# A change to a kernel

A Trainium2 kernel in Tile. Each change is traced through the code before it is run; then its result is given, and at the end why.

## The inputs

From the reference program:

~~~python
D_MODEL = 2048
BATCH = 1
SEQ = 512
DEPTH = 1
MIX_WIDTH = D_MODEL
MLA_WIDTH = D_MODEL // 2
HGRN_WIDTH = MIX_WIDTH - MLA_WIDTH
MLA_HEADS = 8
MLA_V_DIM = MLA_WIDTH // MLA_HEADS
MLA_NOPE_DIM = 128
MLA_ROPE_DIM = 64
MLA_Q_RANK = D_MODEL // 4
MLA_KV_RANK = D_MODEL // 8
ROPE_BASE = 10000.0
Q_BLOCK = 128
HGRN_HEADS = 8
HGRN_KEY_DIM = 128
HGRN_VAL_DIM = HGRN_WIDTH // HGRN_HEADS
HGRN_QK_WIDTH = HGRN_HEADS * HGRN_KEY_DIM
HGRN_CHUNK = 64
D_FF = 4 * D_MODEL
NORM_EPS = 1e-6
N_MOD = 6
IN_WIDTH = MLA_Q_RANK + MLA_KV_RANK + MLA_ROPE_DIM + 3 * HGRN_QK_WIDTH + 2 * HGRN_WIDTH
kernel_name = "hymba_mla_hgrn2_adaln_encoder_layer"
_drawn_inputs = setup_inputs
def setup_inputs(seed: int = 0) -> dict:
    key = jax.random.key(seed)
    ks = jax.random.split(key, 24)
    f32 = jnp.float32
    def nrm(k, shape, fan_in, s=1.0):
        return jax.random.normal(k, shape, f32) * (s * fan_in ** -0.5)
    def gain(k, shape):
        return 1.0 + 0.05 * jax.random.normal(k, shape, f32)
    offs = jax.random.randint(ks[2], (BATCH, 1), 0, 1024, dtype=jnp.int32)
    positions = (jnp.arange(SEQ, dtype=jnp.int32)[None, :] + offs).astype(jnp.int32)
    return {
        "x": jax.random.normal(ks[0], (BATCH, SEQ, D_MODEL), f32),
        "c": jax.random.normal(ks[1], (BATCH, D_MODEL), f32),
        "positions": positions,
        "w_mod": nrm(ks[3], (DEPTH, D_MODEL, N_MOD * D_MODEL), D_MODEL, 0.5),
        "b_mod": 0.01 * jax.random.normal(ks[4], (DEPTH, N_MOD * D_MODEL), f32),
        "pre_mix_g": gain(ks[5], (DEPTH, D_MODEL)),
        "post_mix_g": gain(ks[6], (DEPTH, D_MODEL)),
        "pre_mlp_g": gain(ks[7], (DEPTH, D_MODEL)),
        "post_mlp_g": gain(ks[8], (DEPTH, D_MODEL)),
        "w_in": nrm(ks[9], (DEPTH, D_MODEL, IN_WIDTH), D_MODEL),
        "q_norm_g": gain(ks[10], (DEPTH, MLA_Q_RANK)),
        "kv_norm_g": gain(ks[11], (DEPTH, MLA_KV_RANK)),
        "w_uq": nrm(ks[12], (DEPTH, MLA_Q_RANK, MLA_HEADS * (MLA_NOPE_DIM + MLA_ROPE_DIM)), MLA_Q_RANK),
        "w_ukv": nrm(ks[13], (DEPTH, MLA_KV_RANK, MLA_HEADS * (MLA_NOPE_DIM + MLA_V_DIM)), MLA_KV_RANK),
        "hgrn_norm_g": gain(ks[14], (DEPTH, HGRN_VAL_DIM)),
        "hgrn_lb_logits_fwd": 0.1 * jax.random.normal(ks[15], (DEPTH + 1, HGRN_QK_WIDTH), f32),
        "hgrn_lb_logits_bwd": 0.1 * jax.random.normal(ks[16], (DEPTH + 1, HGRN_QK_WIDTH), f32),
        "w_out": nrm(ks[17], (DEPTH, MIX_WIDTH, D_MODEL), MIX_WIDTH),
        "w_up": nrm(ks[18], (DEPTH, D_MODEL, D_FF), D_MODEL),
        "w_down": nrm(ks[19], (DEPTH, D_FF, D_MODEL), D_FF),
    }
def setup_inputs(seed=0):
    import zlib
    import numpy as np
    out = dict(_drawn_inputs(seed))
    spreads = {}
    factors = {'b_mod': 3.315,
     'post_mix_g': 3.703,
     'pre_mlp_g': 3.606,
     'post_mlp_g': 3.915,
     'q_norm_g': 8.0,
     'kv_norm_g': 8.0,
     'hgrn_norm_g': 17.537,
     'hgrn_lb_logits_fwd': 3.898,
     'hgrn_lb_logits_bwd': 4.306}
    for name, (base, spread) in spreads.items():
        noise = np.random.default_rng([zlib.crc32(name.encode()), seed]).standard_normal(out[name].shape)
        drawn = base * np.exp(spread * noise) if base else spread * noise
        out[name] = __import__('jax').numpy.asarray(drawn.astype(out[name].dtype))
    for name, factor in factors.items():
        out[name] = (out[name] * factor).astype(out[name].dtype)
    return out
~~~

## The kernel

This version passes the check below. Parts that the changes do not touch are left out, as marked.

~~~python
from contextlib import ExitStack
import numpy as np
import concourse.bass as bass
import concourse.tile as tile
from concourse import mybir
from concourse.masks import make_identity
from concourse._compat import with_exitstack
F32 = mybir.dt.float32
F32R = mybir.dt.float32r
I32 = mybir.dt.int32
U8 = mybir.dt.uint8
AF = mybir.ActivationFunctionType
ALU = mybir.AluOpType
AX = mybir.AxisListType
PSUM = bass.MemoryType.PSUM
DRAM = bass.MemoryType.DRAM
P = 128
S = 512
NT = S // P
D = 2048
KD = D // P
FF = 8192
HEADS = 8
EPS = 1e-6
O_Q, O_KV, O_HQ, O_FF, O_FB, O_HI, O_HG = 0, 512, 832, 1856, 2880, 3904, 4928
SM_SCALE = 192.0 ** -0.5
LEVELS = [1, 2, 4, 8, 16, 32, 64]
MAGIC = 12582912.0
PRI = 35
def _pieces(value, n):
    out, rest = [], np.float64(value)
    for _ in range(n):
        p = np.array([rest], np.float32)
        p.view(np.uint32)[:] &= np.uint32(0xFFFFF000)
        out.append(float(p[0]))
        rest = rest - np.float64(p[0])
    return out
@with_exitstack
def encoder_layer(ctx: ExitStack, tc: tile.TileContext, a, out):
    nc = tc.nc
    def pool(name, bufs=1, **kw):
        return tc.tile_pool(name=name, bufs=bufs, reuse_waits="tile", **kw)
    def ap(t, off, dims):
        return bass.AP(t.tensor, t.offset + off, [list(t.ap[0])] + [list(d) for d in dims])
    const = ctx.enter_context(pool("const"))
    stream = ctx.enter_context(pool("stream", 3))
    small = ctx.enter_context(pool("small", 2))
    banks = {}
    def psum(n_mm, n_sd):
        if banks:
            banks["ctx"].close()
        banks["ctx"] = ExitStack()
        banks["mm"] = banks["ctx"].enter_context(pool("mm", n_mm, space=PSUM))
        banks["sd"] = banks["ctx"].enter_context(pool("sd", n_sd, space=PSUM))
    psum(2, 2)
    ctx.callback(lambda: banks["ctx"].close())
    dram = ctx.enter_context(pool("dram", space=DRAM))
    x_d = a["x"][0]
    w_mod, w_in, w_uq, w_ukv = a["w_mod"][0], a["w_in"][0], a["w_uq"][0], a["w_ukv"][0]
    w_out, w_up, w_down = a["w_out"][0], a["w_up"][0], a["w_down"][0]
    x2_d = dram.tile([S, D], F32, name="x2_d")
    def mmt(name):
        return banks["mm"].tile([P, 512], F32, tag="mm", name=name)
    def sdt(name):
        return banks["sd"].tile([P, 512], F32, tag="sd", name=name)
    ident = const.tile([P, P], F32, name="ident")
    make_identity(nc, ident)
    ones = const.tile([P, P], F32, name="ones")
    nc.vector.memset(ones, 1.0)
    eps = const.tile([P, 1], F32, name="eps")
    nc.vector.memset(eps, EPS)
    cols = const.tile([P, 96], F32, name="cols")
    cols2 = const.tile([P, 38], F32, name="cols2")
    cond = const.tile([P, KD], F32, name="cond")
    lbA = const.tile([P, 16], F32, name="lbA")
    lbN = const.tile([P, 16], F32, name="lbN")
    lbB = const.tile([P, 16], F32, name="lbB")
    hgb = const.tile([P, P], F32, name="hgb")
    cosT = const.tile([P, NT, 64], F32, name="cosT")
    sinT = const.tile([P, NT, 64], F32, name="sinT")
    hs = const.tile([P, KD], F32, name="hs")
    hb = const.tile([P, KD], F32, name="hb")
    hs2 = const.tile([P, KD], F32, name="hs2")
    hb2 = const.tile([P, KD], F32, name="hb2")
    def rows(v, lo, hi):
        return v[0, lo * P:hi * P].rearrange("(r p) -> r p", p=P)
    with pool("setup") as sp:
        stc = sp.tile([16, P], F32, name="stc")
        st1 = sp.tile([96, P], F32, name="st1")
        st2 = sp.tile([38, P], F32, name="st2")
        with tc.high_priority(offset=40000):
            nc.scalar.dma_start(stc, rows(a["c"], 0, 16))
            nc.scalar.dma_start(st1[0:16, :], rows(a["pre_mix_g"], 0, 16))
            nc.scalar.dma_start(st1[16:32, :], rows(a["pre_mlp_g"], 0, 16))
            nc.scalar.dma_start(st1[32:64, :], rows(a["b_mod"], 0, 32))
            nc.scalar.dma_start(st1[64:96, :], rows(a["b_mod"], 48, 80))
            nc.scalar.dma_start(st2[0:4, :], rows(a["q_norm_g"], 0, 4))
            nc.scalar.dma_start(st2[4:6, :], rows(a["kv_norm_g"], 0, 2))
            nc.scalar.dma_start(st2[6:22, :], a["hgrn_lb_logits_fwd"].rearrange("l (h p) -> (l h) p", p=P))
            nc.scalar.dma_start(st2[22:38, :], a["hgrn_lb_logits_bwd"].rearrange("l (h p) -> (l h) p", p=P))
            nc.scalar.dma_start(hgb, a["hgrn_norm_g"][0:1, :].partition_broadcast(P)[:, 0, :])
        ps = sdt("ps_c")
        nc.tensor.transpose(ps[:, :16], stc, ident[:16, :16])
        th = sp.tile([P, KD], F32, name="cth")
        nc.scalar.activation(th, ps[:, :16], AF.Tanh, scale=0.5)
        nc.vector.scalar_tensor_tensor(cond, th, 1.0, ps[:, :16], ALU.add, ALU.mult)
        nc.vector.tensor_scalar(cond, cond, 0.5, None, ALU.mult)
        ps = sdt("ps_st1")
        nc.tensor.transpose(ps[:, :96], st1, ident[:96, :96])
        nc.vector.tensor_copy(cols, ps[:, :96])
        ps = sdt("ps_st2")
        nc.tensor.transpose(ps[:, :38], st2, ident[:38, :38])
        nc.vector.tensor_copy(cols2, ps[:, :38])
        lb = sp.tile([P, 16], F32, name="lb")
        mx = sp.tile([P, 16], F32, name="lmx")
        e0 = sp.tile([P, 16], F32, name="le0")
        e1 = sp.tile([P, 16], F32, name="le1")
        for d in range(2):
            l0 = cols2[:, 6 + 16 * d:14 + 16 * d]
            l1 = cols2[:, 14 + 16 * d:22 + 16 * d]
            o = slice(8 * d, 8 * d + 8)
            nc.vector.tensor_tensor(mx[:, o], l0, l1, ALU.max)
# ... lines 123 to 125 left out
        nc.scalar.activation(e1, e1, AF.Exp)
        nc.vector.tensor_tensor(e1, e1, e0, ALU.add)
        nc.vector.reciprocal(e1, e1)
        nc.vector.tensor_tensor(lb, e0, e1, ALU.mult)
        nc.vector.tensor_scalar(lbA, lb, -0.5, 0.5, ALU.mult, ALU.add)
        nc.vector.tensor_scalar(lbN, lb, 0.5, -0.5, ALU.mult, ALU.add)
        nc.vector.tensor_scalar(lbB, lb, 0.5, 0.5, ALU.mult, ALU.add)
    g_mix, g_mlp = cols[:, 0:16], cols[:, 16:32]
    b_sa, b_ca, b_sm, b_cm = cols[:, 32:48], cols[:, 48:64], cols[:, 64:80], cols[:, 80:96]
    gq, gkv = cols2[:, 0:4], cols2[:, 4:6]
    def rope_tables(sp):
        posi = sp.tile([P, NT], I32, name="posi")
        nc.scalar.dma_start(posi, a["positions"][0].rearrange("(t p) -> p t", p=P), allow_slow_non_contiguous=True)
        ifq = sp.tile([P, 32], F32, name="ifq")
        nc.scalar.dma_start(ifq, a["inv_freq"][0:1, :].partition_broadcast(P)[:, 0, :])
        posf = sp.tile([P, NT], F32, name="posf")
        nc.vector.tensor_copy(posf, posi)
        ang = sp.tile([P, NT, 32], F32, name="ang")
        nh = sp.tile([P, NT, 32], F32, name="nh")
        nl = sp.tile([P, NT, 32], F32, name="nl")
        for t in range(NT):
            nc.vector.tensor_scalar(ang[:, t, :], ifq, posf[:, t:t + 1], None, ALU.mult)
        inv2pi = float(np.float32(1.0 / (2.0 * np.pi)))
        nc.vector.tensor_scalar(nl, ang, inv2pi, MAGIC, ALU.mult, ALU.add)
        nc.vector.tensor_scalar(nl, nl, MAGIC, None, ALU.subtract)
        nc.vector.tensor_scalar(nh, nl, 1.0 / 2048.0, MAGIC, ALU.mult, ALU.add)
        nc.vector.tensor_scalar(nh, nh, MAGIC, 2048.0, ALU.subtract, ALU.mult)
        nc.vector.tensor_tensor(nl, nl, nh, ALU.subtract)
        for c in _pieces(2.0 * np.pi, 4):
            nc.vector.scalar_tensor_tensor(ang, nh, -c, ang, ALU.mult, ALU.add)
            nc.vector.scalar_tensor_tensor(ang, nl, -c, ang, ALU.mult, ALU.add)
        pi_lo = float(np.nextafter(np.float32(np.pi), np.float32(0)))
        nc.vector.tensor_scalar(ang, ang, pi_lo, -pi_lo, ALU.min, ALU.max)
        s1 = sp.tile([P, NT, 32], F32, name="s1")
        nc.scalar.activation(s1, ang, AF.Sin)
        sh = sp.tile([P, NT, 32], F32, name="shalf")
        nc.scalar.activation(sh, ang, AF.Sin, scale=0.5)
        nc.vector.tensor_copy(sinT[:, :, 32:64], s1)
        nc.vector.tensor_scalar(sinT[:, :, 0:32], s1, -1.0, None, ALU.mult)
        nc.vector.tensor_tensor(sh, sh, sh, ALU.mult)
        for o in (0, 32):
            nc.vector.tensor_scalar(cosT[:, :, o:o + 32], sh, -2.0, 1.0, ALU.mult, ALU.add)
    def load(pieces, nk, w, own=None):
        raw = own() if own else stream.tile([P, 1024], F32, tag="raw", name="raw", bufs=4)
        v = raw[:, :nk * w].rearrange("p (k n) -> p k n", k=nk)
        off = 0
        for src, n in pieces:
            nc.sync.dma_start(v[:, :, off:off + n], src)
            off += n
        return raw, v
    def split(raw, n):
        H = stream.tile([P, 1024], F32R, tag="wH", name="wH")
        nc.scalar.copy(H[:, :n], raw[:, :n])
        L = stream.tile([P, 1024], F32R, tag="wL", name="wL", bufs=2)
        nc.vector.tensor_tensor(L[:, :n], raw[:, :n], H[:, :n].bitcast(F32), ALU.subtract)
        return H, L
    def wslice(w, k0, nk, c0, n):
        return w[k0 * P:(k0 + nk) * P, c0:c0 + n].rearrange("(k p) n -> p k n", p=P)
    def chunk(pieces, nk, w):
        with tc.high_priority(offset=PRI):
            raw, _ = load(pieces, nk, w)
            H, L = split(raw, nk * w)
        return [t[:, :nk * w].rearrange("p (k n) -> p k n", k=nk) for t in (H, L)]
    def mm3(o, s_h, s_l, m_h, m_l, first, last):
        nc.tensor.matmul(o, s_h, m_h, start=first, stop=False)
        nc.tensor.matmul(o, s_h, m_l, start=False, stop=False)
        nc.tensor.matmul(o, s_l, m_h, start=False, stop=last)
    def hl(h_out, l_out, src):
        nc.scalar.copy(h_out, src)
        nc.vector.tensor_tensor(l_out, src, h_out.bitcast(F32), ALU.subtract)
    def rstd(r, ss, n):
        nc.scalar.activation(r, ss, AF.Sqrt, bias=eps[:, 0:1], scale=1.0 / n)
        nc.vector.reciprocal(r, r)
    def interleave(units, n):
        for _ in range(n):
            if units:
                units.pop(0)()
    def mod_block(accs, spans, fin, own=None):
        st = {}
        w = sum(n for _, n in spans)
        nk = 1024 // w
        def step(c):
            def run():
                with tc.high_priority(offset=PRI):
                    _, v = load([(wslice(w_mod, nk * c, nk, col, n), n) for col, n in spans], nk, w, own)
                    for k in range(nk):
                        kt = nk * c + k
                        if kt == 0:
                            st["acc"] = accs.tile([P, 1024], F32, tag="modacc", name="modacc", bufs=2)
                            nc.vector.tensor_scalar(st["acc"][:, :w], v[:, k, :], cond[:, 0:1], None, ALU.mult)
                        else:
                            nc.vector.scalar_tensor_tensor(st["acc"][:, :w], v[:, k, :], cond[:, kt:kt + 1],
                                                           st["acc"][:, :w], ALU.mult, ALU.add)
            return run
        def end():
            with tc.high_priority(offset=PRI):
                fin(st["acc"])
        return [step(c) for c in range(KD // nk)] + [end]
    def to_cols(h_b, h_s, b_b, b_s, g):
        def fin(acc):
            ps = sdt("modc")
            n = h_b.shape[-1]
            for j in range(2 * n):
                nc.tensor.matmul(ps[:, j:j + 1], acc[:, j * P:(j + 1) * P], ones[:, 0:1], start=True, stop=True)
            nc.vector.tensor_tensor(h_b, ps[:, 0:n], b_b, ALU.add)
            nc.vector.tensor_tensor(h_s, ps[:, n:2 * n], b_s, ALU.add)
            nc.vector.scalar_tensor_tensor(h_s, h_s, 1.0, g, ALU.add, ALU.mult)
        return fin
    def to_row(dst, col, gv, gcol):
        def fin(acc):
            for o in (0, 512):
                bb = gp.tile([P, 512], F32, tag="modb", name="modb", bufs=1)
                nc.sync.dma_start(bb, a["b_mod"][0:1, col + o:col + o + 512].partition_broadcast(P)[:, 0, :])
                gb = gp.tile([P, 512], F32, tag="modg", name="modg", bufs=1)
                nc.sync.dma_start(gb, gv[0:1, gcol + o:gcol + o + 512].partition_broadcast(P)[:, 0, :])
                ps = sdt("modr")
                nc.tensor.matmul(ps, ones, acc[:, o:o + 512], start=True, stop=True)
                d = dst[:, o:o + 512]
                nc.vector.tensor_tensor(d, ps, bb, ALU.add)
                nc.vector.tensor_tensor(d, d, gb, ALU.mult)
        return fin
    def blk(t, i):
        return t[:, 4 * i:4 * i + 4]
    with ExitStack() as ph:
        hp = ph.enter_context(pool("hp"))
        hH = hp.tile([P, KD, S], F32R, name="hH")
        hL = hp.tile([P, KD, S], F32R, name="hL")
        hg = ph.enter_context(pool("hg"))
        masks = hg.tile([P, len(LEVELS), P], U8, name="masks")
        mraw = stream.tile([P, 1024], F32, tag="raw", name="mkraw", bufs=4)
        mv = mraw[:, :len(LEVELS) * P].bitcast(I32).rearrange("p (l t) -> p l t", l=len(LEVELS))
        nc.sync.dma_start(mv, a["masks"].rearrange("l s t -> s l t"))
        nc.gpsimd.tensor_copy(masks, mv)
        gt_t = {}
        def q_tile():
            return hg.tile([P, S], F32, tag="q", name="q", bufs=2)
        def z_tile():
            return hg.tile([P, 2, S], F32, tag="z", name="z", bufs=2)
        def v_tile():
            return hg.tile([P, NT, 256], F32, tag="v", name="v", bufs=2)
        def gate_finish(t, g):
            th = hg.tile([P, S], F32, tag="q", name="gth", bufs=2)
            nc.scalar.activation(th, g[:, t, :], AF.Tanh, scale=0.5)
            nc.gpsimd.tensor_scalar(th, th, 0.5, 0.5, ALU.mult, ALU.add)
            nc.gpsimd.tensor_tensor(g[:, t, :], g[:, t, :], th, ALU.mult)
            gv = g[:, t, :].rearrange("p (h e) -> p h e", h=4)
            nc.gpsimd.tensor_tensor(gv, gv, hgb[:, None, :].broadcast_to([P, 4, P]), ALU.mult)
        def pair_pieces(kind, p, k0, nk):
            o1, o2 = (O_HQ, O_FF) if kind == "qf" else (O_FB, O_HI)
            return [(wslice(w_in, k0, nk, o1 + 256 * p, 256), 256), (wslice(w_in, k0, nk, o2 + 256 * p, 256), 256)]
        def group_pieces(gid, k0, nk):
            kind, p = gid
            if kind == "hg":
                return [(wslice(w_in, k0, nk, O_HG + 512 * p, 512), 512)], 512
            if kind == "ql":
                return [(wslice(w_in, k0, nk, O_Q, 512), 512)], 512
            if kind == "kv":
                return [(wslice(w_in, k0, nk, O_KV, 320), 320)], 320
            return pair_pieces(kind, p, k0, nk), 512
        def bank_mms(gid, n, o, kt, H, L, k, first, last):
            kind = gid[0]
            if kind in ("hg", "ql", "kv"):
                w = 320 if kind == "kv" else 512
                ts_ = slice(n * P, (n + 1) * P)
                mm3(o[:, :w], hH[:, kt, ts_], hL[:, kt, ts_], H[:, k, :], L[:, k, :], first, last)
            elif kind == "qf" or n < 2:
                ns = slice(n * P, (n + 1) * P)
                mm3(o, H[:, k, ns], L[:, k, ns], hH[:, kt, :], hL[:, kt, :], first, last)
            else:
                for t in (2 * n - 4, 2 * n - 3):
                    ts_ = slice(t * P, (t + 1) * P)
# ... lines 297 to 299 left out
        def group_mms(gid, pss, kt, H, L, k, first, last):
            for n in range(4):
                bank_mms(gid, n, pss[n], kt, H, L, k, first, last)
        def run_block(gid, k0, k1, units, per):
            pss = [mmt(f"g{gid[0]}{gid[1]}_{n}") for n in range(4)]
            for kt in range(k0, k1, 2):
                pcs, w = group_pieces(gid, kt, 2)
                H, L = chunk(pcs, 2, w)
                interleave(units, per)
                for n in range(4):
                    for k in range(2):
                        bank_mms(gid, n, pss[n], kt + k, H, L, k, kt + k == k0, kt + k == k1 - 1)
            return pss
        def start_block(gid, k0, k1, units, per, tiles):
# ... lines 314 to 318 left out
            for n, d in enumerate(acc_dst(gid, tiles)):
                ps = mmt(f"s{gid[0]}_{n}")
                for kt in range(k0, k1):
                    H, L = hl_[(kt - k0) // 2]
                    bank_mms(gid, n, ps, kt, H, L, kt % 2, kt == k0, kt == k1 - 1)
                with tc.high_priority(offset=PRI):
                    if k0 == 0:
                        nc.scalar.copy(d, ps)
                    else:
                        nc.vector.tensor_tensor(d, d, ps, ALU.add)
        def acc_dst(gid, tiles):
            kind = gid[0]
            if kind == "hg":
                return [tiles[gid][:, t, :] for t in range(NT)]
            if kind == "qf":
                q0, q1, z0, z1 = tiles[gid]
                return [q0, q1, z0[:, 0, :], z1[:, 0, :]]
            z0, z1, v = tiles[gid]
            return [z0[:, 1, :], z1[:, 1, :], v[:, 0:2, :].rearrange("p a b -> p (a b)"),
                    v[:, 2:4, :].rearrange("p a b -> p (a b)")]
        def evac_direct(gid, pss, tiles):
            d = acc_dst(gid, tiles)
            ctx_ = tc.high_priority(offset=PRI)
            ctx_.__enter__()
            for n in range(4):
                if gid[0] == "qf" and n >= 2 or gid[0] == "bi" and n < 2:
                    nc.scalar.activation(d[n], pss[n], AF.Tanh, scale=0.5)
                else:
                    nc.scalar.copy(d[n], pss[n])
            ctx_.__exit__(None, None, None)
        def hgrn_head(hd, q, z, v, j, gate):
            w = wk
            KR = w.tile([P, 2, S], F32, tag="KR", name="KR")
            QP = w.tile([P, 2, S], F32, tag="QP", name="QP")
            A = w.tile([P, NT, S], F32, tag="A", name="A")
# ... lines 354 to 358 left out
            M = w.tile([P, S], F32, tag="M", name="M", bufs=2)
# ... lines 360 to 367 left out
            for h in LEVELS + [128, 256]:
                if h < 128:
                    M = w.tile([P, S], F32, tag="M", name="M", bufs=2)
# ... lines 371 to 381 left out
                elif h == 128:
# ... lines 383 to 389 left out
                    nc.scalar.copy(ap(A, P, [[1280, 2], [384, 2], [1, P]]),
                                   ps.rearrange("p (x b i) -> p x b i", x=2, b=2))
                else:
                    for b in range(2):
                        ps = sdt("h256")
                        for s in range(2):
                            st = 2 * b + s
                            nc.tensor.matmul(ps[:, s * 256:(s + 1) * 256], KR[:, b, st * P:(st + 1) * P],
                                             QP[:, 1 - b, (1 - b) * 256:(2 - b) * 256], start=True, stop=True)
                        nc.scalar.copy(ap(A, 256 + 768 * b, [[S, 2], [1, 256]]), ps.rearrange("p (x i) -> p x i", x=2))
                np_ = nblk // 2
                if h < 256:
                    kv = ap(KR, 0, [[2 * h, np_], [S + h, 2], [1, h]])
                    if h == 1:
                        nc.vector.tensor_tensor(kv, kv, ap(z, 1, [[2, np_], [S - 1, 2], [0, 1]]), ALU.mult)
                        for d in range(2):
                            qv = QP[:, 1 - d, 1 - d::2]
                            nc.vector.tensor_tensor(qv, qv, z[:, d, d::2], ALU.mult)
                    else:
                        qv = ap(QP, 0, [[2 * h, np_], [S + h, 2], [1, h]])
                        nc.vector.tensor_tensor(kv, kv, ap(T, 1, [[2, np_], [nblk - 1, 2], [0, h]]), ALU.mult)
                        nc.vector.tensor_tensor(qv, qv, ap(T, nblk + 1, [[2, np_], [nblk - 1, 2], [0, h]]), ALU.mult)
                if h < 128:
                    odd = LEVELS.index(h) % 2
                    T2 = w.tile([P, 3, np_], F32, tag=f"T{2 + odd}", name="T2")
                    if h == 1:
                        zv = z.rearrange("p d (x i) -> p d x i", i=2)
                        nc.gpsimd.tensor_tensor(T2[:, 0:2, :], zv[:, :, :, 0], zv[:, :, :, 1], ALU.mult)
                        nc.gpsimd.tensor_tensor(T2[:, 2, :], zv[:, 0, :, 0], zv[:, 0, :, 1], ALU.mult)
                    else:
                        nc.gpsimd.tensor_tensor(T2, ap(T, 0, [[nblk, 3], [2, np_]]), ap(T, 1, [[nblk, 3], [2, np_]]),
                                                ALU.mult)
                    T = T2
                    nblk = np_
            ops = sdt("ho")
            for t in range(NT):
                for s in range(NT):
                    nc.tensor.matmul(ops[:, t * P:(t + 1) * P], A[:, s, t * P:(t + 1) * P],
                                     v[:, s, j * P:(j + 1) * P], start=(s == 0), stop=(s == NT - 1))
            r_t = w.tile([P, S], F32, tag="M", name="rt", bufs=2).rearrange("p (t e) -> p t e", t=NT)
            ss = small.tile([P, NT], F32, tag="ss", name="ss")
# ... lines 431 to 433 left out
            for t in range(NT):
                nc.vector.scalar_tensor_tensor(r_t[:, t, :], ops[:, t * P:(t + 1) * P], ss[:, t:t + 1],
                                               gate[:, t, (hd % 4) * P:(hd % 4 + 1) * P], ALU.mult, ALU.mult)
            ps = sdt("hT")
            for t in range(NT):
                nc.tensor.transpose(ps[:, t * P:(t + 1) * P], r_t[:, t, :], ident)
            hl(recH[:, :, hd, :], recL[:, :, hd, :], ps.rearrange("p (t s) -> p t s", t=NT))
        def hgrn_pair(p, tiles, raw):
            q0, q1, z0, z1 = tiles[("qf", p)]
            v = tiles[("bi", p)][2]
            for j, (q, z) in enumerate(((q0, z0), (q1, z1))):
                if raw:
                    nc.scalar.activation(z, z, AF.Tanh, scale=0.5)
                hgrn_head(2 * p + j, q, z, v, j, gt_t[p // 2])
        def pair_tiles(kind, p, tiles):
            if kind == "qf":
                tiles[("qf", p)] = [q_tile(), q_tile(), z_tile(), z_tile()]
            else:
                tiles[("bi", p)] = tiles[("qf", p)][2:] + [v_tile()]
        tiles = {}
        with pool("start", side="right") as stp:
            xn = stp.tile([P, NT, D], F32, name="xn")
            ss = small.tile([P, NT], F32, tag="ssl", name="ssx")
            def mraw():
                return stp.tile([P, 1024], F32, tag="mraw", name="mraw", bufs=4)
            bounds = [0, 2, 4, 8, 12, 16]
            mod = []
            for i in range(5):
                k0, k1 = bounds[i], bounds[i + 1]
                w = (k1 - k0) * P
                ks = slice(k0, k1)
                mod.append(mod_block(hg, [(P * k0, w), (2048 + P * k0, w)],
                                     to_cols(hb[:, ks], hs[:, ks], b_sa[:, ks], b_ca[:, ks], g_mix[:, ks]), mraw))
            with tc.high_priority(offset=15000):
                cuts = [0, 0, 2, 4, len(mod[0])]
                for t in range(NT):
                    with tc.high_priority(offset=PRI):
                        nc.sync.dma_start(xn[:, t, :], x_d[t * P:(t + 1) * P, :])
                    for u in mod[0][cuts[t]:cuts[t + 1]]:
                        u()
            with tc.high_priority(offset=10000):
                for t in range(NT):
                    junk = hL[:, 12:16, :].rearrange("p k s -> p (k s)")
                    nc.scalar.activation(junk, xn[:, t, :], AF.Square, accum_out=ss[:, t:t + 1])
                    rstd(ss[:, t:t + 1], ss[:, t:t + 1], D)
                    nc.scalar.activation(xn[:, t, :], xn[:, t, :], AF.Copy, scale=ss[:, t:t + 1])
            g0 = hg.tile([P, NT, 512], F32, tag="gate", name="gate", bufs=2)
            gt_t[0] = g0
            tiles[("hg", 0)] = g0
            pair_tiles("qf", 0, tiles)
            pair_tiles("bi", 0, tiles)
            g1 = hg.tile([P, NT, 512], F32, tag="gate", name="gate", bufs=2)
            gt_t[1] = g1
            order = [("hg", 0), ("qf", 0), ("bi", 0)]
            res = [banks["mm"].tile([P, 512], F32, tag="res", name=f"res{t}", bufs=4) for t in range(NT)]
            for i in range(5):
                k0, k1 = bounds[i], bounds[i + 1]
                with tc.high_priority(offset=PRI):
                    for kt in range(k0, k1):
                        ps = sdt("xT")
                        for t in range(NT):
                            nc.tensor.transpose(ps[:, t * P:(t + 1) * P], xn[:, t, kt * P:(kt + 1) * P], ident)
                        hv = stp.tile([P, S], F32, tag="hv", name="hv", bufs=2)
                        nc.scalar.activation(hv, ps, AF.Identity, scale=hs[:, kt:kt + 1], bias=hb[:, kt:kt + 1])
                        nc.scalar.copy(hH[:, kt, :], hv)
                        nc.gpsimd.tensor_tensor(hL[:, kt, :], hv, hH[:, kt, :].bitcast(F32), ALU.subtract)
                nxt = mod[i + 1] if i < 4 else []
                for gid in order:
                    start_block(gid, k0, k1, nxt, 2, tiles)
                for kt in range(k0, k1, 2):
                    pcs, w = group_pieces(("hg", 1), kt, 2)
                    H, L = chunk(pcs, 2, w)
                    interleave(nxt, 2)
                    for k in range(2):
                        group_mms(("hg", 1), res, kt + k, H, L, k, kt + k == 0, kt + k == KD - 1)
                interleave(nxt, len(nxt))
            for t in range(NT):
                nc.scalar.copy(g1[:, t, :], res[t])
            for t in range(NT):
                gate_finish(t, g0)
                gate_finish(t, g1)
        psum(5, 3)
        with pool("trig", side="right") as tp:
            rope_tables(tp)
        recp = ctx.enter_context(pool("recp", side="right"))
        recH = recp.tile([P, NT, 8, P], F32R, name="recH")
        recL = recp.tile([P, NT, 8, P], F32R, name="recL")
        wk_ctx = ExitStack()
        wk = wk_ctx.enter_context(pool("wk", side="right"))
        units = []
        for i in range(4):
            units += mod_block(hg, [(3 * 2048 + 512 * i, 512), (4 * 2048 + 512 * i, 512)],
                               to_cols(blk(hb2, i), blk(hs2, i), blk(b_sm, i), blk(b_cm, i), blk(g_mlp, i)))
        hgrn_pair(0, tiles, True)
        for p in range(1, 4):
            for kind in ("qf", "bi"):
                gid = (kind, p)
                pss = run_block(gid, 0, KD, units, 1)
                pair_tiles(kind, p, tiles)
                evac_direct(gid, pss, tiles)
# ... lines 534 to 537 left out
        kvH = front.tile([P, 2, S], F32R, name="kvH")
        kvL = front.tile([P, 2, S], F32R, name="kvL")
        qlH = front.tile([P, 4, S], F32R, name="qlH")
        qlL = front.tile([P, 4, S], F32R, name="qlL")
        krr = small.tile([P, NT, 64], F32, tag="krr", name="krr", bufs=1)
        for gid, w, dH, dL, gain in ((("kv", 0), 256, kvH, kvL, gkv), (("ql", 0), 512, qlH, qlL, gq)):
            pss = run_block(gid, 0, KD, units, 1)
            if w == 256:
                t4 = v_tile()
                dst = [t4[:, t, :] for t in range(NT)]
            else:
                t2 = [z_tile(), z_tile()]
                dst = [t2[t // 2][:, t % 2, :] for t in range(NT)]
            ss = small.tile([P, NT], F32, tag="ssl", name="ssl")
            hi = tc.high_priority(offset=PRI)
            hi.__enter__()
            for t in range(NT):
                nc.scalar.activation(dst[t], pss[t][:, :w], AF.Square, accum_out=ss[:, t:t + 1])
                if w == 256:
                    nc.vector.tensor_copy(krr[:, t, :], pss[t][:, 256:320])
            rstd(ss, ss, w)
            for t in range(NT):
                nc.vector.tensor_scalar(dst[t], pss[t][:, :w], ss[:, t:t + 1], None, ALU.mult)
            hi.__exit__(None, None, None)
            for kt in range(w // P):
                ps = sdt("latT")
                for t in range(NT):
                    nc.tensor.transpose(ps[:, t * P:(t + 1) * P], dst[t][:, kt * P:(kt + 1) * P], ident)
                nc.scalar.activation(dH[:, kt, :], ps, AF.Copy, scale=gain[:, kt:kt + 1])
                nc.vector.scalar_tensor_tensor(dL[:, kt, :], ps, gain[:, kt:kt + 1], dH[:, kt, :].bitcast(F32),
                                               ALU.mult, ALU.subtract)
        interleave(units, len(units))
    attp = ctx.enter_context(pool("attp"))
    atH = attp.tile([P, NT, 8, P], F32R, name="atH")
    atL = attp.tile([P, NT, 8, P], F32R, name="atL")
    with ExitStack() as ph:
        rop = ph.enter_context(pool("rop"))
        QS = rop.tile([P, HEADS, S], F32R, name="QS")
        KS = rop.tile([P, S], F32R, name="KS")
        KX = rop.tile([P, S], F32R, name="KX")
        def rotate(dst, src, t, n, tmp):
            c = cosT[:, t, :][:, None, :].broadcast_to([P, n, 64])
            nc.vector.tensor_tensor(dst, src, c, ALU.mult)
            for o in (0, 32):
                s_ = sinT[:, t, o:o + 32][:, None, :].broadcast_to([P, n, 32])
                nc.vector.tensor_tensor(tmp[:, :, o:o + 32], src[:, :, 32 - o:64 - o], s_, ALU.mult)
            nc.vector.tensor_tensor(dst, dst, tmp, ALU.add)
        with pool("rtmp", 2) as rt:
            ps = sdt("krT")
            for t in range(NT):
                rk = rt.tile([P, 2, 64], F32, tag="rk", name="rk")
                tmp = rt.tile([P, 1, 64], F32, tag="rkt", name="rkt")
# ... lines 590 to 594 left out
            for k0 in range(0, 4, 2):
                src = w_uq[k0 * P:(k0 + 2) * P, :].rearrange("(k p) (h c) -> p k h c", p=P, c=192)
                with tc.high_priority(offset=PRI):
                    raw = stream.tile([P, 1024], F32, tag="raw", name="raw", bufs=4)
# ... lines 599 to 601 left out
                    H, L = split(raw, 1024)
# ... lines 603 to 608 left out
            for t in range(NT):
                rq = rt.tile([P, HEADS, 2, 64], F32, tag="rq", name="rq")
                tmp = rt.tile([P, HEADS, 64], F32, tag="rqt", name="rqt")
# ... lines 612 to 624 left out
        def weights(pp):
            with tc.high_priority(offset=PRI):
                raw = stream.tile([P, 1024], F32, tag="raw", name="raw", bufs=4)
                rv = raw.rearrange("p (k h c) -> p k h c", k=4, h=2)
                src = w_uq.rearrange("(k p) (h c) -> p k h c", p=P, c=192)
                for j in range(2):
                    nc.sync.dma_start(rv[:, :, j, :], src[:, :, 2 * pp + j, 0:P])
                qw = [t.rearrange("p (k h c) -> p k h c", k=4, h=2) for t in split(raw, 1024)]
            kw = [t.rearrange("p k (h b c) -> p k h b c", h=2, b=2)
                  for t in chunk([(wslice(w_ukv, 0, 2, 512 * pp, 512), 512)], 2, 512)]
            wts[pp] = qw + kw
        def project(hd):
# ... lines 637 to 643 left out
            qH = hd_p.tile([P, S], F32R, tag="qH", name="qH")
            qL = hd_p.tile([P, S], F32R, tag="qL", name="qL")
# ... lines 646 to 649 left out
            kH = hd_p.tile([P, S], F32R, tag="kH", name="kH")
            kL = hd_p.tile([P, S], F32R, tag="kL", name="kL")
            hl(kH, kL, ps)
            qk[hd] = (qH, qL, kH, kL)
            if j == 0:
                vH = hd_p.tile([P, NT, 256], F32R, tag="vH", name="vH")
                vL = hd_p.tile([P, NT, 256], F32R, tag="vL", name="vL")
# ... lines 657 to 667 left out
        def scores(hd, t):
# ... lines 669 to 674 left out
            st = small.tile([P, 4], F32, tag="sm", name="sm", bufs=4)
            nc.vector.reduce_max(st[:, 0:1], ps, axis=AX.X)
            nc.vector.tensor_scalar(st[:, 1:2], st[:, 0:1], -SM_SCALE, None, ALU.mult)
            pe = hd_p.tile([P, S], F32, tag="pe", name="pe")
# ... lines 679 to 682 left out
        def flip(hd, t):
            if t == 0:
                pt_t[hd] = (hd_p.tile([P, NT, S], F32R, tag="pH", name="pH", bufs=1),
                            hd_p.tile([P, NT, S], F32R, tag="pL", name="pL", bufs=1))
            pH, pL = pt_t[hd]
            pe = pe_t.pop((hd, t))
            pt = mmt("pT")
            for k in range(NT):
                nc.tensor.transpose(pt[:, k * P:(k + 1) * P], pe[:, k * P:(k + 1) * P], ident)
            ts_ = slice(t * P, (t + 1) * P)
            hl(pH[:, :, ts_], pL[:, :, ts_], pt.rearrange("p (k s) -> p k s", k=NT))
        def weigh(hd):
            pp, j = hd // 2, hd % 2
            vH, vL = vv[pp]
            pH, pL = pt_t.pop(hd)
            ps = mmt("av")
            for k in range(NT):
                mm3(ps, vH[:, k, j * P:(j + 1) * P], vL[:, k, j * P:(j + 1) * P], pH[:, k, :], pL[:, k, :],
                    k == 0, k == NT - 1)
            hl(atH[:, :, hd, :], atL[:, :, hd, :], ps.rearrange("p (t s) -> p t s", t=NT))
# ... lines 703 to 723 left out
    def cat(kt):
        return (atH, atL, kt) if kt < 8 else (recH, recL, kt - 8)
    gp = ctx.enter_context(pool("gp"))
    G = gp.tile([P, D], F32, name="G")
    with ExitStack() as ph:
        wo = ph.enter_context(pool("wo"))
        GA = wo.tile([P, D], F32, name="GA")
        mix = wo.tile([P, NT, D], F32, name="mix")
        ssm = small.tile([P, NT, 4], F32, tag="ssm", name="ssm", bufs=1)
# ... lines 733 to 737 left out
        def project_out(c, toks, per):
            pss = {t: mmt(f"wo{t}") for t in toks}
            for i in range(0, KD, 2):
                H, L = chunk([(wslice(w_out, kts[i], 2, 512 * c, 512), 512)], 2, 512)
# ... lines 742 to 748 left out
            for t in toks:
                jk = wo.tile([P, S], F32, tag="jk", name="jk", bufs=1)
                nc.scalar.activation(jk, pss[t], AF.Square, accum_out=ssm[:, t, c:c + 1])
                nc.vector.tensor_tensor(mix[:, t, cs], pss[t], GA[:, cs], ALU.mult)
        def residual(t):
            xr = wo.tile([P, D], F32, tag="xr", name="xr", bufs=2)
            nc.sync.dma_start(xr, x_d[t * P:(t + 1) * P, :])
            m = mix[:, t, :]
            r = small.tile([P, 2], F32, tag="r2", name="r2")
# ... lines 758 to 764 left out
            for g in range(4):
# ... lines 766 to 768 left out
                hv = wo.tile([P, S], F32, tag="hv2", name="hv2", bufs=2)
# ... lines 770 to 786 left out
    with ExitStack() as ph:
        ml = ph.enter_context(pool("ml"))
        y = ml.tile([P, NT, D], F32, name="y")
# ... lines 790 to 793 left out
        NG = FF // 512
        def up(g, halves=((0, 4),)):
            pss = [mmt(f"up{n}") for n in range(4)]
            for t0, t1 in halves:
                for k0 in range(0, KD, 2):
                    H, L = chunk([(wslice(w_up, k0, 2, 512 * g, 512), 512)], 2, 512)
# ... lines 800 to 807 left out
            uH = ml.tile([P, 4, S], F32R, tag="uH", name="uH", bufs=2)
            uL = ml.tile([P, 4, S], F32R, tag="uL", name="uL", bufs=2)
            for n in range(4):
                r = ml.tile([P, S], F32, tag="relu", name="relu", bufs=2)
# ... lines 812 to 815 left out
        def down(g, u):
            uH, uL = u
            for c in range(4):
                pss = [mmt(f"dn{t}") for t in range(NT)]
                for k0 in range(0, 4, 2):
                    H, L = chunk([(wslice(w_down, 4 * g + k0, 2, 512 * c, 512), 512)], 2, 512)
# ... lines 822 to 832 left out
        def down_last(g, u):
            uH, uL = u
            held = []
            for i in range(8):
                c, k0 = i // 2, 2 * (i % 2)
                with tc.high_priority(offset=PRI):
# ... lines 839 to 841 left out
                    H = ap(dH, o, [[1, 1024]])
                    L = ap(dL, o, [[1, 1024]])
                    hl(H, L, raw)
                held.append((ap(dH, o, [[512, 2], [1, 512]]), ap(dL, o, [[512, 2], [1, 512]])))
            for t in range(NT):
                ts_ = slice(t * P, (t + 1) * P)
                xr = ml.tile([P, D], F32, tag="x2r", name="x2r")
                nc.sync.dma_start(xr, x2_d[t * P:(t + 1) * P, :])
                r = small.tile([P, 6], F32, tag="r6", name="r6")
                for c in range(4):
                    cs = slice(512 * c, 512 * c + 512)
                    ps = mmt(f"dl{t}")
                    for k in range(4):
                        H, L = held[2 * c + k // 2]
# ... lines 856 to 858 left out
                    jk = ml.tile([P, S], F32, tag="relu", name="yjk", bufs=2)
# ... lines 860 to 873 left out
_INS = ["x", "c", "positions", "w_mod", "b_mod", "pre_mix_g", "post_mix_g", "pre_mlp_g", "post_mlp_g", "w_in",
        "q_norm_g", "kv_norm_g", "w_uq", "w_ukv", "hgrn_norm_g", "hgrn_lb_logits_fwd", "hgrn_lb_logits_bwd",
        "w_out", "w_up", "w_down"]
def _constants():
    s = np.arange(P)[:, None]
    t = np.arange(P)[None, :]
    masks = np.stack([((s // h) ^ 1) == (t // h) for h in LEVELS]).astype(np.int32)
    inv_freq = (10000.0 ** (-np.arange(32) / 32.0)).astype(np.float32)
    return {"masks": masks, "inv_freq": inv_freq[None, :]}
def build(nc, shapes):
    aps = {n: nc.dram_tensor(f"in_{n}_dram", s, mybir.dt.from_np(np.dtype(d)), kind="ExternalInput").ap()
           for n, (s, d) in shapes.items()}
    out = nc.dram_tensor("out_0_dram", (1, S, D), F32, kind="ExternalOutput").ap()
    with tile.TileContext(nc) as tc:
        encoder_layer(tc, aps, out[0])
def kernel(**inputs):
    import concourse.bacc as bacc
    from concourse.bass_utils import run_bass_kernel_spmd
    arrays = {n: np.ascontiguousarray(inputs[n]) for n in _INS}
    arrays.update(_constants())
    nc = bacc.Bacc("TRN2", target_bir_lowering=False, num_devices=1)
    build(nc, {n: (v.shape, v.dtype) for n, v in arrays.items()})
    r = run_bass_kernel_spmd(nc, [{f"in_{n}_dram": v for n, v in arrays.items()}], core_ids=[0])
    return r.results[0]["out_0_dram"]
~~~

## The check

Each version is built for the chip and then run in the instruction-level simulator with its race detector on. The run must end, and the outputs must be finite and agree with the reference within bounds. A version can fail by a data race, a semaphore race, a deadlock, NaN or inf, wrong values, a read of memory that it has not written, or a refusal by the build. The simulator fills memory that was never written with NaN and refuses most reads of bytes that still belong to an earlier tile. Tile gives a tile its slot at its first write; tiles of one tag take their slots in the order in which the code first writes them, while other ready work may be reordered; a deadlock over slots is found when the kernel is built. The race detector takes semaphore waits and drains, with what follows from them, as order. Queue order serves between TensorE's matmuls and transposes, except in the row-tile case below; on another engine it does not order a compute instruction's write after an earlier compute instruction's read, whatever the distance. It also counts as data races, when nothing orders them, two engines on one PSUM bank and 32-partition quadrant, reads included; two matmuls from different row tiles of one tiling mode into one bank and quadrant; and two Pool instructions in which different Q7 cores both read or both write the same 16 partitions, the cores being counted from each operand's start partition. A wait on an engine's compute instruction covers its earlier compute instructions. Most reads of SBUF or PSUM bytes last written under another tensor's name are refused, padding included.

## Change 1, to the kernel above

~~~diff
--- before.py
+++ after.py
@@ -85,31 +85,36 @@
     def rows(v, lo, hi):
         return v[0, lo * P:hi * P].rearrange("(r p) -> r p", p=P)
     with pool("setup") as sp:
-        stc = sp.tile([16, P], F32, name="stc")
-        st1 = sp.tile([96, P], F32, name="st1")
-        st2 = sp.tile([38, P], F32, name="st2")
+        stc = sp.tile([P, P], F32, tag="st", name="stc")
         with tc.high_priority(offset=40000):
-            nc.scalar.dma_start(stc, rows(a["c"], 0, 16))
+            nc.scalar.dma_start(stc[0:16, :], rows(a["c"], 0, 16))
+        ps = sdt("ps_c")
+        nc.tensor.transpose(ps[:, :16], stc[0:16, :], ident[:16, :16])
+        th = sp.tile([P, KD], F32, name="cth")
+        nc.scalar.activation(th, ps[:, :16], AF.Tanh, scale=0.5)
+        nc.vector.scalar_tensor_tensor(cond, th, 1.0, ps[:, :16], ALU.add, ALU.mult)
+        nc.vector.tensor_scalar(cond, cond, 0.5, None, ALU.mult)
+        st1 = sp.tile([P, P], F32, tag="st", name="st1")
+        with tc.high_priority(offset=14000):
             nc.scalar.dma_start(st1[0:16, :], rows(a["pre_mix_g"], 0, 16))
             nc.scalar.dma_start(st1[16:32, :], rows(a["pre_mlp_g"], 0, 16))
             nc.scalar.dma_start(st1[32:64, :], rows(a["b_mod"], 0, 32))
             nc.scalar.dma_start(st1[64:96, :], rows(a["b_mod"], 48, 80))
-            nc.scalar.dma_start(st2[0:4, :], rows(a["q_norm_g"], 0, 4))
-            nc.scalar.dma_start(st2[4:6, :], rows(a["kv_norm_g"], 0, 2))
-            nc.scalar.dma_start(st2[6:22, :], a["hgrn_lb_logits_fwd"].rearrange("l (h p) -> (l h) p", p=P))
-            nc.scalar.dma_start(st2[22:38, :], a["hgrn_lb_logits_bwd"].rearrange("l (h p) -> (l h) p", p=P))
-            nc.scalar.dma_start(hgb, a["hgrn_norm_g"][0:1, :].partition_broadcast(P)[:, 0, :])
-        ps = sdt("ps_c")
-        nc.tensor.transpose(ps[:, :16], stc, ident[:16, :16])
-        th = sp.tile([P, KD], F32, name="cth")
-        nc.scalar.activation(th, ps[:, :16], AF.Tanh, scale=0.5)
-        nc.vector.scalar_tensor_tensor(cond, th, 1.0, ps[:, :16], ALU.add, ALU.mult)
-        nc.vector.tensor_scalar(cond, cond, 0.5, None, ALU.mult)
         ps = sdt("ps_st1")
-        nc.tensor.transpose(ps[:, :96], st1, ident[:96, :96])
+        nc.tensor.transpose(ps[:, :96], st1[:96, :], ident[:96, :96])
         nc.vector.tensor_copy(cols, ps[:, :96])
+    g_mix, g_mlp = cols[:, 0:16], cols[:, 16:32]
+    b_sa, b_ca, b_sm, b_cm = cols[:, 32:48], cols[:, 48:64], cols[:, 64:80], cols[:, 80:96]
+    gq, gkv = cols2[:, 0:4], cols2[:, 4:6]
+    def lower_bounds(sp):
+        st2 = sp.tile([P, P], F32, name="st2")
+        nc.scalar.dma_start(st2[0:4, :], rows(a["q_norm_g"], 0, 4))
+        nc.scalar.dma_start(st2[4:6, :], rows(a["kv_norm_g"], 0, 2))
+        nc.scalar.dma_start(st2[6:22, :], a["hgrn_lb_logits_fwd"].rearrange("l (h p) -> (l h) p", p=P))
+        nc.scalar.dma_start(st2[22:38, :], a["hgrn_lb_logits_bwd"].rearrange("l (h p) -> (l h) p", p=P))
+        nc.scalar.dma_start(hgb, a["hgrn_norm_g"][0:1, :].partition_broadcast(P)[:, 0, :])
         ps = sdt("ps_st2")
-        nc.tensor.transpose(ps[:, :38], st2, ident[:38, :38])
+        nc.tensor.transpose(ps[:, :38], st2[:38, :], ident[:38, :38])
         nc.vector.tensor_copy(cols2, ps[:, :38])
         lb = sp.tile([P, 16], F32, name="lb")
         mx = sp.tile([P, 16], F32, name="lmx")
@@ -130,9 +135,6 @@
         nc.vector.tensor_scalar(lbA, lb, -0.5, 0.5, ALU.mult, ALU.add)
         nc.vector.tensor_scalar(lbN, lb, 0.5, -0.5, ALU.mult, ALU.add)
         nc.vector.tensor_scalar(lbB, lb, 0.5, 0.5, ALU.mult, ALU.add)
-    g_mix, g_mlp = cols[:, 0:16], cols[:, 16:32]
-    b_sa, b_ca, b_sm, b_cm = cols[:, 32:48], cols[:, 48:64], cols[:, 64:80], cols[:, 80:96]
-    gq, gkv = cols2[:, 0:4], cols2[:, 4:6]
     def rope_tables(sp):
         posi = sp.tile([P, NT], I32, name="posi")
         nc.scalar.dma_start(posi, a["positions"][0].rearrange("(t p) -> p t", p=P), allow_slow_non_contiguous=True)
@@ -170,7 +172,10 @@
         v = raw[:, :nk * w].rearrange("p (k n) -> p k n", k=nk)
         off = 0
         for src, n in pieces:
-            nc.sync.dma_start(v[:, :, off:off + n], src)
+            dst = v[:, :, off:off + n]
+            if src.shape[1] != nk:
+                dst = dst[:, 0].rearrange("p (g c) -> p g c", g=2)
+            nc.sync.dma_start(dst, src)
             off += n
         return raw, v
     def split(raw, n):
@@ -204,10 +209,16 @@
         st = {}
         w = sum(n for _, n in spans)
         nk = 1024 // w
+        def source(k0, nk):
+            (c0, n), c1 = spans[0], spans[-1][0]
+            if nk > 1 or len(spans) == 1:
+                return [(wslice(w_mod, k0, nk, col, n), n) for col, n in spans]
+            src = wslice(w_mod, k0, nk, c0, c1 - c0 + D)
+            return [(src[:, 0].rearrange("p (g c) -> p g c", c=D)[:, :, 0:n], 2 * n)]
         def step(c):
             def run():
                 with tc.high_priority(offset=PRI):
-                    _, v = load([(wslice(w_mod, nk * c, nk, col, n), n) for col, n in spans], nk, w, own)
+                    _, v = load(source(nk * c, nk), nk, w, own)
                     for k in range(nk):
                         kt = nk * c + k
                         if kt == 0:
@@ -468,7 +479,7 @@
                 cuts = [0, 0, 2, 4, len(mod[0])]
                 for t in range(NT):
                     with tc.high_priority(offset=PRI):
-                        nc.sync.dma_start(xn[:, t, :], x_d[t * P:(t + 1) * P, :])
+                        nc.scalar.dma_start(xn[:, t, :], x_d[t * P:(t + 1) * P, :])
                     for u in mod[0][cuts[t]:cuts[t + 1]]:
                         u()
             with tc.high_priority(offset=10000):
@@ -514,6 +525,7 @@
                 gate_finish(t, g1)
         psum(5, 3)
         with pool("trig", side="right") as tp:
+            lower_bounds(tp)
             rope_tables(tp)
         recp = ctx.enter_context(pool("recp", side="right"))
         recH = recp.tile([P, NT, 8, P], F32R, name="recH")
~~~

### Trace

1. The diff, hunk by hunk.
 - Setup hunk: `stc` and `st1` become `[P, P]` tiles of one tag `"st"` in the `setup` pool (bufs=1). `stc` is loaded, transposed and turned into `cond` before `st1` is first written. The `st1` DMAs get offset 14000 instead of 40000.
 - Same hunk: the `st2` loads, the `hgb` load, the `ps_st2` transpose, the copy to `cols2` and the lower-bound arithmetic (`lbA`, `lbN`, `lbB`) move into a function `lower_bounds(sp)`. The slices `g_mix` to `gkv` move up.
 - `load`: when `src.shape[1] != nk`, the destination is viewed as two groups.
 - `mod_block`: new `source`, which merges two spans into one DMA when nk is 1.
 - `xn` loads move from `nc.sync` to `nc.scalar`.
 - Trig hunk: `lower_bounds(tp)` is called after `psum(5, 3)`, before `rope_tables(tp)`.

2. Tag `"st"`, one slot. Could `st1` wait on `stc` for ever? `st1`'s first write, `nc.scalar.dma_start(st1[0:16, :], ...)`, needs `stc` released. `stc`'s only reader is `nc.tensor.transpose(ps[:, :16], stc[0:16, :], ident[:16, :16])`, which needs the `stc` DMA, `ident` and one `sd` bank. None of these needs `st1`. Two `sd` buffers exist, and `ps_c` and `ps_st1` are the first two. The order of first writes is `stc`, `st1`, as written. No cycle.

3. Bytes of `st1`: the DMAs write rows 0-15, 16-31, 32-63 and 64-95 under the name `st1`. The transpose reads `st1[:96, :]`, exactly those rows. For `stc`, rows 0-15 are written and `stc[0:16, :]` is read. Rows 96-127 are never read. The operands start at partition 0 and the identities are 16 and 96 square, so the transposes give `[128, 16]` and `[128, 96]`. Closed by the slices themselves.

4. `source`, first `mod` block: `bounds` gives k0=0, k1=2, spans (0, 256) and (2048, 256), so w=512 and nk=2. The branch `nk > 1` returns the old list, and each piece has `shape[1]` 2 = nk. Unchanged. Block 1 (k0=2, k1=4) is the same.

5. `source`, block 2: k0=4, k1=8, spans (512, 512) and (2560, 512), w=1024, nk=1. The slice has width 2560-512+2048 = 4096, columns 512 to 4607. `[:, 0]` gives `[128, 4096]`; the rearrange with c=2048 gives `[128, 2, 2048]`; `[:, :, 0:512]` selects columns 512-1023 and 2560-3071. Those are the two old spans. In `load`, `src.shape[1]` is 2 and nk is 1, so `dst[:, 0]` is `[128, 1024]`, viewed `[128, 2, 512]`: group 0 goes to columns 0-511, group 1 to 512-1023. This is the old layout. The destination's partitions are dim 0 alone, and both sides are contiguous in the last dim.

6. Last case in bounds? Block 4 starts at 1536 and ends at 5632. The later `units` have c0 = 6144 + 512*i with c1 - c0 = 2048; at i=3 the slice is 7680 to 11776, below 12288. Closed. Single-span row blocks take `len(spans) == 1`: `shape[1]` is 1 and nk is 1. Weight chunks use nk=2 with sources of `shape[1]` 2. No caller takes the new view by accident.

7. `xn` on `nc.scalar`: a plain load, legal on the ACT queue, which the Trainium skill's DMA page lists as HWDGE like SP. Could the ACT queue block on itself? By data and slots, the loads wait on nothing but the slot of `xn`, and the `st1` DMAs only for the `ps_c` transpose, a TensorE instruction fed by `stc`'s DMA. `Square` on `xn[:, t, :]` waits for the load, which Tile orders. No cycle.

8. Moved readers of `cols`: `to_cols(... b_sa ... g_mix ...)` runs in the start phase; `cols` is still written in setup by `nc.vector.tensor_copy(cols, ps[:, :96])`. `gq` and `gkv` are only views when made; they are read in the latent block, after `lower_bounds(tp)`. The printed uses of `cols2` come later than that call. The lower-bound columns are not used in any printed line before it; `hgrn_head`, partly left out, is first called by `hgrn_pair(0, tiles, True)`, after `lower_bounds(tp)`.

9. Who writes `hgb` before its first read? Its only printed writer is now `nc.scalar.dma_start(hgb, a["hgrn_norm_g"]...)` inside `lower_bounds`. Its reader is in `gate_finish`: `nc.gpsimd.tensor_tensor(gv, gv, hgb[:, None, :].broadcast_to([P, 4, P]), ALU.mult)`. The calls stand at the end of the `start` block:
 `for t in range(NT): gate_finish(t, g0); gate_finish(t, g1)`.
 That block precedes `psum(5, 3)` and `with pool("trig", side="right") as tp: lower_bounds(tp)`. So in program order eight reads (t=0 to 3, two gates) come before the one write.

10. Could Tile still put the DMA first? Dependencies are taken from the order in which instructions are traced. At the t=0 call `hgb` has no earlier writer, so there is no read-after-write edge. The later DMA becomes a write after these reads and must wait for all eight. It therefore cannot supply them; no priority moves it ahead of an edge that runs the other way.

11. Could an unseen line write `hgb`? The left-out lines 123 to 125 lie in the lower-bound arithmetic, now in `lower_bounds` too. Lines 297 to 299 and 314 to 318 are in `bank_mms` and `start_block`; in the version before the change the `hgb` DMA in setup was its load, and the diff deletes it there. `hgb` comes from `const.tile` with no memset. The 512 bytes per partition are unwritten when read, and a tile gets its slot only at its first write, so the read even precedes the slot.

12. `lower_bounds` itself: `st2` rows 0-3, 4-5, 6-21 and 22-37 are written, and `st2[:38, :]` is read. It uses one `sd` bank of the new three. The `trig` pool grows by under 1 KiB where the 32 KiB `xn` has just been released; no space question.

13. Weighing. The merged DMA, the shared slot and the ACT-queue loads close. The move of the `hgb` load past `gate_finish` does not: it is certain on every schedule, since the write is ordered behind the reads. If the reads run, the simulator sees never-written bytes (NaN) in the product with `gv`; if the builder meets the tile without a slot, the cause is the same. The forecast is a read of memory never written, at the first `gate_finish`. NaN further on, or a build-time stop over the missing slot, are lesser possibilities for how it is reported.

Verdict before the run: it reads memory that it has not written, or goes out of bounds (chance of passing: 3 in 100).

### Result

The version read memory that it had not written, or went out of bounds.

~~~text
RuntimeError: Attempt to read data for sbuf tensor hgb_88 (id: 15) accessed memory that's uninitialized
~~~

## Trying a fix

Step 9 found this fault: `hgb_88` in the message is the tile `hgb`, unwritten when `gate_finish` reads it. A repair must trace its load before the first `gate_finish`. The place just ahead of those calls keeps the load out of setup, as the change wanted.

~~~diff
--- before.py
+++ after.py
@@ -113,5 +113,4 @@
         nc.scalar.dma_start(st2[6:22, :], a["hgrn_lb_logits_fwd"].rearrange("l (h p) -> (l h) p", p=P))
         nc.scalar.dma_start(st2[22:38, :], a["hgrn_lb_logits_bwd"].rearrange("l (h p) -> (l h) p", p=P))
-        nc.scalar.dma_start(hgb, a["hgrn_norm_g"][0:1, :].partition_broadcast(P)[:, 0, :])
         ps = sdt("ps_st2")
         nc.tensor.transpose(ps[:, :38], st2[:38, :], ident[:38, :38])
@@ -519,4 +518,5 @@
                         group_mms(("hg", 1), res, kt + k, H, L, k, kt + k == 0, kt + k == KD - 1)
                 interleave(nxt, len(nxt))
+            nc.scalar.dma_start(hgb, a["hgrn_norm_g"][0:1, :].partition_broadcast(P)[:, 0, :])
             for t in range(NT):
                 nc.scalar.copy(g1[:, t, :], res[t])
~~~

The load writes all 128 columns of `hgb` on all partitions before any of the eight `gate_finish` calls, so each read gets an edge to it. It waits on no other tile and adds no bytes. The other moved tiles, `cols2`, `lbA`, `lbN` and `lbB`, are written before their printed readers. A second fault could lie in the merged DMA or in a left-out reader, but the printed slices agree, so a pass is likely. Chance of passing: 90 in 100.

The patched version passed the check.

The pass confirms that the load traced ahead of the eight `gate_finish` calls supplies their reads; the patched version was not run on a chip. This cures the fault: the reads gain a real write before them, and no order between other tiles is added. Only the deferral of the `hgb` load into the `trig` pool is given up. The merged DMA, the shared `"st"` slot and the `xn` queue passed together, and no run tested each alone.

## Why change 1 failed

The rule that decides the case is the builder's: dependencies follow the traced order, so a write traced after a read waits for it and cannot supply it. Before the change, the load stood in the `setup` pool, traced ahead of every reader.

A chip would be harmed too, by the code: all eight products would use whatever lay in those bytes instead of the gain.

The trace in hindsight. The forecast was right, by the true cause. Steps 9 to 11 decided it, and they hold.

Step 11's "the read even precedes the slot" follows the check's rule on slots, but it did not stop the build: the message shows a build that ended and a simulated read of a named SBUF tensor. That settles step 13's doubt about a build-time stop or NaN further on.

Recounted and right: 5632 and 11776 in step 6, 32 KiB for `xn` and under 1 KiB growth in step 12.

Step 6 on "Single-span row blocks" and on no caller taking the new view rests partly on left-out calls, and step 8 on a partly left-out `hgrn_head`. No printed line reads `lbA`, `lbN` or `lbB`, so what the try says of their readers rests on left-out lines too. The patched version keeps the merged DMA, the shared `"st"` slot, the `xn` loads on `nc.scalar` and the rest of `lower_bounds`, and it passed; this bears out the steps that closed them, on this check.

To carry over. When a block of setup loads moves into a function called later, list every tile it writes and find each one's first read in traced order; here one gain tile was read before the new call.
